# A change to a kernel

A Trainium2 kernel in raw Bass. Each change is traced through the code before it is run; then its result is given, and at the end why.

## The inputs

From the reference program:

~~~python
D_MODEL = 2048
BATCH = 1
SEQ = 256
DEPTH = 2
GRID_W = 64
CTX_LEN = 256
N_MIXERS = 2
N_RET_LAYERS = (DEPTH + 1) // 2
N_ATTN_LAYERS = DEPTH // 2
RET_HEADS = 8
RET_DK = D_MODEL // RET_HEADS
RET_DV = 2 * RET_DK
RET_CHUNK = 128
RET_QK_W = RET_HEADS * RET_DK
RET_V_W = RET_HEADS * RET_DV
RET_IN = 2 * RET_QK_W + 2 * RET_V_W
ATTN_HEADS = 16
ATTN_KV_HEADS = 4
ATTN_HEAD_DIM = D_MODEL // ATTN_HEADS
ATTN_GROUP = ATTN_HEADS // ATTN_KV_HEADS
WINDOW = 128
ATTN_BLOCK = 128
ATTN_Q_W = ATTN_HEADS * ATTN_HEAD_DIM
ATTN_KV_W = ATTN_KV_HEADS * ATTN_HEAD_DIM
ATTN_IN = 2 * ATTN_Q_W + 2 * ATTN_KV_W
ROPE_BASE = 10000.0
EPS = 1e-6
NEG_INF = -1e30
DEPTH_2 = 1
MEM_LEN = 256
HEAD_DIM = 128
MOBA_HEADS = 8
MOBA_BLOCK = 256
MOBA_TOPK = 3
MOBA_Q_CHUNK = 16
DIL_CONFIGS = ((128, 1), (512, 4), (2048, 16))
DIL_HEADS_PER_GROUP = 4
MEM_HEADS = 4
MEM_HEAD_DIM = 256
ROPE_THETA = 10000.0
RMS_EPS = 1e-6
NEG = -1e30
N_BRANCH = 3
W_A = MOBA_HEADS * HEAD_DIM
def setup_inputs(seed=0):
    out = dict(first_inputs(seed))
    for name, value in second_inputs(seed + 1).items():
        if name != "x":
            out[name + "_2"] = value
    return out
def setup_inputs(seed=0):
    import zlib
    import numpy as np
    out = dict(_drawn_inputs(seed))
    spreads = {}
    factors = {'ada_b': 5.337,
     'ret_norm_gain': 2.804,
     'attn_q_gain': 8.0,
     'attn_k_gain': 8.0,
     'attn_sink': 8.0,
     'norm_in_g_2': 6.421,
     'norm_mem_g_2': 8.0}
    for name, (base, spread) in spreads.items():
        noise = np.random.default_rng([zlib.crc32(name.encode()), seed]).standard_normal(out[name].shape)
        drawn = base * np.exp(spread * noise) if base else spread * noise
        out[name] = __import__('jax').numpy.asarray(drawn.astype(out[name].dtype))
    for name, factor in factors.items():
        out[name] = (out[name] * factor).astype(out[name].dtype)
    return out
~~~

## The kernel

This version passes the check below. Parts that the changes do not touch are left out, as marked.

~~~python
from contextlib import ExitStack
import numpy as np
import concourse.bass as bass
from concourse import mybir
F32, F32R, BF16 = mybir.dt.float32, mybir.dt.float32r, mybir.dt.bfloat16
ALU, ACT = mybir.AluOpType, mybir.ActivationFunctionType
AX = mybir.AxisListType
P = 128
D_MODEL = 2048
KT = D_MODEL // P
L = 256
T = 2 * L
DEPTH = 2
RET_HEADS, RET_DK, RET_DV = 8, 256, 512
# ... lines 15 to 34 left out
BANKS = 8
SLOTS = 4
# ... lines 37 to 39 left out
LAT, SIDE, BOTH = slice(0, L), slice(L, T), slice(0, T)
def columns(sizes):
    at, out = 0, {}
    for name, n in sizes:
        out[name] = (at, n)
        at += n
    return out, at
# ... lines 47 to 55 stand in the diff
    p = np.arange(P)
    t = np.arange(L)
    tables = np.zeros((P, TABLES_N), f32)
    def put(name, value):
        at, n = TABLES[name]
# ... lines 61 to 67 stand in the diff
        ang = pos.astype(f32) * inv[:, None]
        sign = np.where(p % (2 * half) < half, -1.0, 1.0).astype(f32)[:, None]
        return np.cos(ang).astype(f32), (np.sin(ang) * sign).astype(f32)
    row, col = np.broadcast_to(t // GRID_W, (P, L)), np.broadcast_to(t % GRID_W, (P, L))
    cr, sr = rope(row, 64)
    cc, sc = rope(col, 64)
    rope0 = np.concatenate([cr, cc, sr, sc], 1)
    rope1 = np.concatenate(rope(np.where(p[:, None] < HEAD // 2, row, col), 32), 1)
    rope2 = np.concatenate(rope(np.broadcast_to(t, (P, L)), 64), 1)
    i = p[:, None] + P * np.arange(2)[None, :]
    delta = i[:, :, None] - t[None, None, :]
    mask1 = np.zeros((P, 2, T), f32)
    mask1[:, :, :L] = np.where(np.abs(delta) <= WINDOW, 0.0, NEG)
    causal = np.where(delta >= 0, 0.0, NEG)
    dilated = [np.where((delta >= 0) & (delta <= w) & (delta % d == 0), 0.0, NEG) for w, d in DIL]
    mask2 = np.concatenate([causal.reshape(P, -1), np.stack(dilated, 2).reshape(P, -1)], 1)
# ... lines 84 to 103 stand in the diff
        for k in range(0, k_tiles, 8):
            out.append((what, name, 0, k, 8, n0, P))
    def ada(layer, n, chunks=range(4)):
        for c in chunks:
            out.append((("ada", layer, n), "ada_w", layer, 4 * c, 4, n * 2 * P, 2 * P))
    def values(what, name, n0, c):
        out.append((what, name, 0, 2 * c, 2, n0, 512))
    def beside(h, *slot):
        for layer, n, c in BESIDE[h].get(slot, ((), (), ()))[0]:
# ... lines 113 to 133 stand in the diff
            beside(h, "t", j)
        for j in range(4):
            tile(("g", h, j), "ret_w_in", 2 * RET_Q + RET_V + h * RET_DV + j * P)
            beside(h, "t", 4 + j)
        if h < RET_HEADS - 1:
            for c in range(8):
                values(("v", h + 1), "ret_w_in", 2 * RET_Q + (h + 1) * RET_DV, c)
                beside(h, "v", c)
        else:
            for n in (20, 21):
                ada(1, n)
        for n in range(KT // 2):
            out.append((("ret_out", h), "ret_w_out", 0, 4 * h, 4, n * 2 * P, 2 * P))
    for n in (22, 23):
        ada(1, n)
# ... lines 149 to 195 left out
CHUNKS = len(STREAM)
WHERE = {}
# ... lines 198 to 200 left out
RAW_USE = [b[0][0] == "ada" for b in STREAM]
SPLIT = [c for c in range(CHUNKS) if not RAW_USE[c]]
Q = [0]
# ... lines 204 to 206 left out
SLOT = [c % (WIDE if c < EARLY else SLOTS) for c in range(CHUNKS)]
# ... lines 208 to 212 left out
NEEDS = []
# ... lines 214 to 217 left out
class Signal:
    def __init__(self, sem, known):
        self.sem, self.known, self.n, self.values = sem, known, 0, {}
    def up(self, *what, by=1):
        self.n += by
        self.values[what] = self.n
        return self.sem, by
    def at(self, *what):
        return self.sem, self.known.get(what, 1)
    def now(self):
# ... lines 228 to 248 left out
    def up(self, *what):
        return self.sems[self.of(*what)], 1
    def at(self, *what):
        b, n = self.known.get(what, (0, 1))
        return self.sems[b], n
# ... lines 254 to 261 left out
class Signals:
    def __init__(self, nc, ctx, known):
        def sem(name):
            return ctx.enter_context(nc.semaphore(f"s_{name}"))
        self.hi, self.lo, self.mm = sem("hi"), sem("lo"), sem("mm")
        self.raw = [sem(f"raw{i}") for i in range(WIDE)]
        self.load = {name: sem(f"load_{name}") for name in LOADS}
        self.banks = Banks([sem(f"emptied{b}") for b in range(BANKS)], known.get("banks", {}))
# ... lines 270 to 274 left out
class Memory:
    def __init__(self, nc, ctx):
        def sb(name, shape, dt=F32):
            return ctx.enter_context(nc.sbuf_tensor(name, shape, dt))
        self.psum = [ctx.enter_context(nc.psum_tensor(f"bank{b}", [P, 512], F32)) for b in range(BANKS)]
# ... lines 280 to 282 left out
        self.res = sb("res", [P, KT, T])
        at = nc.sbuf_base
# ... lines 285 to 289 left out
        self.rstd = sb("rstd", [P, T])
# ... lines 291 to 293 left out
        self.tab = sb("tab", [P, TABLES_N])
# ... lines 295 to 301 left out
        def stage():
            at = [base]
            def place(name, shape, dt=F32, line=None):
# ... lines 305 to 311 left out
        at, sb = stage()
# ... lines 313 to 321 left out
        self.o_rstd = sb("o_rstd", [P, T])
        self.rope0 = sb("r_rope", [P, 4, L])
# ... lines 324 to 332 left out
        self.mem_k = self.qk[:, :, :].rearrange("p a (b c) -> p (a b) c", c=L)
        self.mem_v = self.g.rearrange("p (t a) b -> p t (a b)", t=2)
        self.mem_t = [self.s_ctx[:, j // 2, j % 2 * L:(j % 2 + 1) * L] for j in range(4)]
        self.h_t0 = [self.s_ctx[:, 0, :], self.s_ctx[:, 1, :], self.decay[:, 0, :], self.decay[:, 1, :]]
        at, sb = stage()
# ... lines 338 to 355 left out
        at, sb = stage()
# ... lines 357 to 377 left out
    def param(self, name, k=0, n=None):
        at, size = PARAMS[name]
        return self.par[:, at + k:at + k + n] if n else self.par[:, at:at + size]
    def table(self, name):
        at, size = TABLES[name]
        return self.tab[:, at:at + size]
def flat(x):
    return x.rearrange("p a b -> p (a b)")
def diff(m, mt, shift):
    at = TABLES["diff"][0] + DIFF0 - P * mt + shift
    return m.tab[:, at:at + L]
def sync_program(nc, m, s, d):
    sp = nc.sync
    sp.dma_start(m.par[:, :], d["params"]).then_inc(s.load["par"], 16)
    for c in range(CHUNKS):
        slot, before = SLOT[c], BEFORE[c]
        if before is not None and RAW_USE[before]:
            sp.wait_ge(s.mm, before + 1)
        elif before is not None:
            sp.wait_ge(s.lo, Q[before] + 1)
        sp.dma_start(m.raw[slot][:, :], d["stream"][c]).then_inc(s.raw[slot], 16)
    for k in range(0, KT, 4):
        sp.wait_ge(*s["final"].at(k + 3))
        sp.dma_start(d["out"][:, k:k + 4, :], m.res[:, k:k + 4, LAT]).then_inc(s.load["out"], 16)
    sp.wait_ge(s.load["out"], 16 * KT // 4)
# ... lines 403 to 409 stand in the diff
            pe.wait_ge(*banks.free(b))
        return m.psum[b]
    def weights(c):
        pe.wait_ge(s.lo, Q[c] + 1)
        return m.w_hi[Q[c] % SLOTS], m.w_lo[Q[c] % SLOTS]
# ... lines 415 to 419 left out
    def tile(what, cols, k_tiles=KT, k0=0, acts=None):
        xh, xl = acts or ((m.h_hi, m.h_lo) if what[0] in ("qk", "g") else (m.h2_hi, m.h2_lo))
        out = bank(*what)[:, 0:cols.stop - cols.start]
        for first in range(0, k_tiles, 8):
            if what == ("mk", 0):
                pe.wait_ge(*s["h_lo"].at("mem", first + 7))
            wh, wl = weights(FIRST[what] + first // 8)
            for k in range(first, first + 8):
                w = slice((k - first) * P, (k - first + 1) * P)
                mm = product(out, (wh[:, w], wl[:, w]), (xh[:, k0 + k, cols], xl[:, k0 + k, cols]),
                             k == 0, k == k_tiles - 1)
            mm.then_inc(s.mm, 1)
    def pair(what, c, cols, acts, k0=0):
# ... lines 433 to 453 left out
    def ada_chunk(layer, n, c):
# ... lines 455 to 463 left out
        if c == 3:
            banks.drop("ada", layer, n)
    def ada(layer, n):
        for c in range(4):
            ada_chunk(layer, n, c)
    def ada_turn(layer, n):
        out = bank("ada_t", layer, n)
        pe.wait_ge(*banks.at("ada", layer, n))
        part = m.part[GROUPS.index((layer, n)) % 2]
        for j in range(2):
            mm = pe.matmul(out[:, 2 * j:2 * j + 2], part[:, j * P:(j + 1) * P], ones_parts, start=True, stop=True)
        mm.then_inc(*s["ada_turned"].up(layer, n))
    def beside(h, *place):
        chunks, _, turned = BESIDE[h].get(place, ((), (), ()))
        for layer, n in turned:
            ada_turn(layer, n)
        for layer, n, c in chunks:
            ada_chunk(layer, n, c)
    def mean(what, cols):
        out = bank("mean", what)
        pe.wait_ge(*s["sq_sum"].at(what, KT - 1))
        pe.matmul(out[:, 0:cols.stop - cols.start], m.ones_mean[:, :], m.sq_sum[:, cols], start=True, stop=True
                  ).then_inc(*s["meaned"].up(what))
# ... lines 487 to 539 stand in the diff
        last = h == RET_HEADS - 1
        for j in range(4):
            tile(("qk", h, j), BOTH)
            beside(h, "t", j)
        for j in range(2):
            tile(("g", h, j), BOTH)
            beside(h, "t", 4 + j)
# ... lines 547 to 637 left out
        for n, tiles in enumerate(values):
# ... lines 639 to 750 left out
    for h in range(MEM_HEADS):
# ... lines 752 to 763 left out
        pe.wait_ge(s.load["kv_in"], 32)
        pe.wait_ge(*banks.at("me_q", h, 1))
        scores(("me", h), None, [(0, L, [(m.m_q[:, n, :], m.res[:, h * 2 + n, SIDE]) for n in range(2)])], L)
# ... lines 767 to 779 left out
    for n in range(KT):
        tile(("wo", n), SIDE)
    mean("x3", LAT)
def scalar_program(nc, m, s, d):
# ... lines 784 to 791 stand in the diff
            if n >= SLOTS:
                act.wait_ge(s.mm, SPLIT[n - SLOTS] + 1)
            act.activation(m.w_hi[n % SLOTS][:, :], m.raw[SLOT[raw]][:, :], ACT.Copy).then_inc(s.hi, 1)
    def ahead(what, n=2):
        weights_to(WHERE[what][n - 1])
    def done(what, n=2):
        act.wait_ge(s.mm, WHERE[what][n - 1] + 1)
    def psum(*what):
        return m.psum[banks.of(*what)]
    def square(what, k, x):
        if k == 0:
            act.activation(x[0], x[1], ACT.Square).then_inc(*s["squared"].up(what, 0))
            return
        if k > 2:
            act.wait_ge(*s["sq_sum"].at(what, k - 2))
        act.activation(x[0], x[1], ACT.Square).then_inc(*s["squared"].up(what, k))
    def sq_out(k, cols):
        return m.sq_sum[:, cols] if k == 0 else m.sq[k % 2][:, cols]
    def ada_part(layer, n):
        ahead(("ada", layer, n), 4)
        done(("ada", layer, n), 4)
        at = GROUPS.index((layer, n))
        if at >= 2:
            act.wait_ge(*s["ada_turned"].at(*GROUPS[at - 2]))
        act.activation(m.part[at % 2][:, :], psum("ada", layer, n)[:, 0:L], ACT.Copy).then_inc(*banks.up("ada", layer, n))
    def beside(h, *place):
        for layer, n in BESIDE[h].get(place, ((), (), ()))[1]:
            ada_part(layer, n)
    def root(what, meaned, out):
        act.wait_ge(*meaned)
        act.activation(out, psum(*what)[:, 0:out.shape[1]], ACT.Sqrt, bias=m.eps[:, 0:1]).then_inc(*banks.up(*what))
    def h_mods(layer, k, h_t):
        t = h_t[k % 4]
        act.wait_ge(*s["h_raw"].at(layer, k))
        act.wait_ge(*banks.at("ada_t", layer, k // 2))
        act.wait_ge(*banks.at("ada_t", layer, 8 + k // 2))
        for side, c in ((0, LAT), (1, SIDE)):
            act.activation(t[:, c], t[:, c], ACT.Identity, scale=m.mod[layer][:, KT + k, side:side + 1],
                           bias=m.mod[layer][:, k, side:side + 1]).then_inc(*s["h_mod"].up(layer, k, side))
# ... lines 831 to 833 left out
    def h_parts(layer, k, h_t):
        h_mods(layer, k, h_t)
        h_high(layer, k, h_t)
    def values(what, tiles, v, cols=slice(0, 512)):
        for t in range(tiles):
            act.activation(v[:, t, cols], psum(*what, t)[:, :], ACT.Copy).then_inc(*banks.up(*what, t))
    def tanh(what, out, cols=LAT):
        ahead(what)
        done(what)
        act.activation(out, psum(*what)[:, cols], ACT.Tanh, scale=0.5).then_inc(*s["tanh"].up(*what))
    def swap(what, out, x, half, source):
        act.wait_ge(*source)
        for p0 in range(0, P, 2 * half):
# ... lines 847 to 853 stand in the diff
    act.activation(m.cond_t[:, :, :], m.param("cond").rearrange("p (k b) -> p k b", b=2), ACT.Tanh, scale=0.5
                   ).then_inc(*s["cond_act"].up("tanh"))
    act.wait_ge(*s["dve_step"].at("logit"))
    act.activation(m.lt[1][:, :], m.lt[0][:, :], ACT.Exp).then_inc(*s["cond_act"].up("logit"))
    for k in range(KT):
# ... lines 859 to 919 stand in the diff
        for j in range(4):
            ahead(("qk", h, j))
            swap((h, j), m.tmp[j % 2], m.qk[:, j, LAT], 64, banks.at("qk", h, j))
            beside(h, "t", j)
        for mt in range(2):
            act.wait_ge(*s["decay_arg"].at(h, mt))
            act.activation(m.decay[:, mt, SIDE], m.decay[:, mt, SIDE], ACT.Exp)
            act.activation(m.decay[:, mt, LAT], diff(m, mt, L), ACT.Exp, scale=m.lg[:, fwd:fwd + 1])
            act.activation(m.tmp[mt][:, :], diff(m, mt, -L), ACT.Exp, scale=m.nlg[:, bwd:bwd + 1]
                           ).then_inc(*s["decay_exp"].up(h, mt))
        for j in range(3):
            tanh(("g", h, j), m.g[:, j, :], BOTH)
            beside(h, "t", 4 + j)
        def squares_of_head():
            for j in range(4):
                act.wait_ge(*s["o_out"].at(h, j))
                act.activation(m.qk[:, j, :], psum("o", h, j)[:, :], ACT.Square).then_inc(*s["o_squared"].up(h, j))
        def highs_of_head():
            for j in range(4):
                act.wait_ge(*s["o_normed"].at(h, j))
                act.activation(m.o_hi[:, j, :], m.g[:, j, :], ACT.Copy).then_inc(*s["o_hi"].up(h, j))
        if not last:
            tanh(("g", h, 3), m.g[:, 3, :], BOTH)
            beside(h, "t", 7)
# ... lines 944 to 953 stand in the diff
            squares_of_head()
            tanh(("g", h, 3), m.g[:, 3, :], BOTH)
            beside(h, "t", 7)
            root(("o_mean", h), s["o_meaned"].at(h), m.o_rstd[:, :])
            ada_part(1, 20)
            highs_of_head()
            ada_part(1, 21)
        for n in range(KT // 2):
            weights_to(FIRST["ret_out", h] + n)
            if last:
                for j in range(2):
                    k = 2 * n + j
                    act.wait_ge(*banks.at("ret_out", h, n, j))
                    square("x1", k, (sq_out(k, BOTH), m.res[:, k, :]))
    ada_part(1, 22)
    root(("mean", "x1"), s["meaned"].at("x1"), m.rstd[:, :])
    ada_part(1, 23)
    act.wait_ge(*s["added"].at("ret", RET_HEADS - 1))
    act.dma_start(m.rope1[:, :, :], d["rope1"].rearrange("p (a b) -> p a b", a=2)).then_inc(s.load["attn_tables"], 16)
    act.dma_start(m.mask1[:, :, :], d["mask1"].rearrange("p (a b) -> p a b", a=2)).then_inc(s.load["attn_tables"], 16)
# ... lines 974 to 985 left out
    def norm(what, i, x, before):
        if before:
            act.wait_ge(*s["roped"].at(*before))
# ... lines 989 to 1082 left out
    act.dma_start(m.rope2[:, :, :], d["rope2"].rearrange("p (a b) -> p a b", a=2)).then_inc(s.load["block_tables"], 16)
    act.dma_start(m.mask2[:, :], d["mask2"]).then_inc(s.load["block_tables"], 16)
# ... lines 1085 to 1153 left out
    for h in range(MEM_HEADS):
# ... lines 1155 to 1162 left out
        else:
# ... lines 1164 to 1166 left out
            act.wait_ge(s.load["kv_out"], 32)
            act.dma_start(m.res[:, 0:8, SIDE], d["mem_kv"][:, 0:8, :]).then_inc(s.load["kv_in"], 16)
            act.dma_start(m.res[:, 8:16, SIDE], d["mem_kv"][:, 8:16, :]).then_inc(s.load["kv_in"], 16)
# ... lines 1170 to 1173 left out
        act.wait_ge(s.load["kv_in"], 32)
# ... lines 1175 to 1182 left out
    def gate(p, name, j, before):
        if before:
            act.wait_ge(*s["merged"].at(*before))
        ahead((name, p, j))
        done((name, p, j))
        act.activation(m.sig[j], psum(name, p, j)[:, LAT], ACT.Tanh, scale=0.5).then_inc(*banks.up(name, p, j))
    act.wait_ge(*s["y_lo"].at("me", MEM_HEADS - 1, 1))
    for p in range(KT // 2):
        weights_to(FIRST["pb", p])
        for j in range(2):
            gate(p, "gb", j, (p - 1, "gm", j) if p else None)
        for j in range(2):
            weights_to(FIRST["pa", p, j])
            gate(p, "ga", j, (p, "gb", j))
            weights_to(FIRST["pm", p, j])
            gate(p, "gm", j, (p, "ga", j))
            act.wait_ge(*s["merged"].at(p, "gm", j))
            act.activation(m.h2_hi[:, 2 * p + j, SIDE], m.merged[j], ACT.Copy).then_inc(*s["m_hi"].up(2 * p + j))
    for n in range(KT):
        ahead(("wo", n))
        act.wait_ge(*banks.at("wo", n))
        square("x3", n, (sq_out(n, LAT), m.res[:, n, LAT]))
    root(("mean", "x3"), s["meaned"].at("x3"), m.rstd[:, LAT])
def vector_program(nc, m, s):
    dve = nc.vector
# ... lines 1208 to 1215 stand in the diff
            slot = n % SLOTS
            dve.tensor_tensor(m.w_lo[slot][:, :], m.raw[SLOT[raw]][:, :], m.w_hi[slot][:, :].bitcast(F32), ALU.subtract
                              ).then_inc(s.lo, 1)
    def ahead(what, n=2):
        weights_to(WHERE[what][n - 1])
    def done(what, n=2):
        dve.wait_ge(s.mm, WHERE[what][n - 1] + 1)
    def psum(*what):
        return m.psum[banks.of(*what)]
    def add_square(what, k, cols):
        if k == 0:
            return
        dve.wait_ge(*s["squared"].at(what, k))
        if k > 1:
            dve.wait_ge(*s["sq_sum"].at(what, k - 1))
        dve.tensor_tensor(m.sq_sum[:, cols], m.sq_sum[:, cols], m.sq[k % 2][:, cols], ALU.add
                          ).then_inc(*s["sq_sum"].up(what, k))
    def ada_add(layer, n):
        dve.wait_ge(*s["ada_turned"].at(layer, n))
        for j in range(2):
            k, x = 2 * n + j, psum("ada_t", layer, n)[:, 2 * j:2 * j + 2]
            if KT <= k < 2 * KT:
                i = dve.tensor_scalar(m.mod[layer][:, k, :], x, m.bias1[:, layer, k - KT:k - KT + 1],
                                      m.param(f"gain{layer}", k - KT, 1), ALU.add, op1=ALU.mult)
            else:
                i = dve.tensor_scalar(m.mod[layer][:, k, :], x, m.param(f"ada_b{layer}", k, 1), None, ALU.add)
        i.then_inc(*banks.up("ada_t", layer, n))
    def beside(h, *place):
        for layer, n in BESIDE[h].get(place, ((), (), ()))[2]:
            ada_add(layer, n)
    def reciprocal(what, x, key):
        dve.wait_ge(*banks.at(*what))
        dve.reciprocal(x, x).then_inc(*s["rstd"].up(*key))
    def h_raws(layer, c, h_t):
        if c >= 2:
            dve.wait_ge(*s["h_lo"].at(layer, 2 * c - 3))
        for k in (2 * c, 2 * c + 1):
            dve.tensor_tensor(h_t[k % 4], m.res[:, k, :], m.rstd[:, :], ALU.mult).then_inc(*s["h_raw"].up(layer, k))
# ... lines 1254 to 1259 left out
    def rotate(what, x, swapped, cos, sin, own):
# ... lines 1261 to 1264 left out
        dve.wait_ge(*step.now())
        dve.tensor_tensor(x, x, swapped, ALU.add).then_inc(*s["roped"].up(*what))
    def silu(what, g, cols=LAT):
# ... lines 1268 to 1274 left out
    dve.wait_ge(s.load["par"], 16)
# ... lines 1276 to 1279 left out
    dve.wait_ge(*step.now())
    dve.tensor_scalar(m.cond[:, :, 0:2], m.cond_t[:, :, :], 0.5, None, ALU.mult).then_inc(*s["cond_done"].up())
    weights_to(0)
    logit = m.param("logit")
    lt = [x[:, :] for x in m.lt]
    dve.tensor_scalar(lt[0], logit, -1.0, None, ALU.mult).then_inc(*step.up())
    dve.wait_ge(*step.now())
# ... lines 1287 to 1289 left out
    dve.wait_ge(*step.now())
    dve.reciprocal(lt[0], lt[0]).then_inc(*step.up())
    dve.wait_ge(*step.now())
    dve.tensor_tensor(lt[0], lt[0], lt[1], ALU.mult).then_inc(*step.up())
    dve.wait_ge(*step.now())
    dve.tensor_tensor(lt[2], lt[0], lt[0], ALU.mult).then_inc(*step.up())
    dve.wait_ge(*step.now())
    dve.tensor_scalar(lt[3], lt[2], 1.0 / (2 * LOG1P_TERMS - 1), None, ALU.mult).then_inc(*step.up())
    for n in range(LOG1P_TERMS - 2, 0, -1):
        dve.wait_ge(*step.now())
        dve.scalar_tensor_tensor(out=lt[3], in0=lt[3], scalar=1.0 / (2 * n + 1), in1=lt[2], op0=ALU.add, op1=ALU.mult
                                 ).then_inc(*step.up())
    dve.wait_ge(*step.now())
    dve.tensor_scalar(lt[3], lt[3], 1.0, -2.0, ALU.add, op1=ALU.mult).then_inc(*step.up())
    dve.wait_ge(*step.now())
    dve.tensor_tensor(lt[3], lt[3], lt[0], ALU.mult).then_inc(*step.up())
    dve.wait_ge(*step.now())
    dve.scalar_tensor_tensor(out=m.lg[:, :], in0=logit, scalar=0.0, in1=lt[3], op0=ALU.min, op1=ALU.add
# ... lines 1308 to 1314 stand in the diff
    for layer in range(DEPTH):
        i = dve.tensor_scalar(m.bias1[:, layer, :], m.param(f"ada_b{layer}", KT, KT), 1.0, None, ALU.add)
    i.then_inc(*step.up("bias1"))
    for k in range(KT):
        add_square("mem", k, SIDE)
# ... lines 1320 to 1326 stand in the diff
        if i:
            dve.wait_ge(*s["h_lo"].at("mem", ks[0] - 1))
        for k in ks:
            dve.scalar_tensor_tensor(out=m.mem_t[k % 4], in0=m.mem_raw[:, k, :], scalar=m.param("mem_gain", k, 1),
                                     in1=m.rstd[:, SIDE], op0=ALU.mult, op1=ALU.mult).then_inc(*s["h_raw"].up("mem", k))
        for k in ks:
# ... lines 1333 to 1380 stand in the diff
        for side in sides:
            cols = (LAT, SIDE)[side]
            i = dve.scalar_tensor_tensor(out=m.res[:, tile, cols], in0=psum(*what)[:, cols],
                                         scalar=m.mod[layer][:, 2 * KT + tile, side:side + 1], in1=m.res[:, tile, cols],
                                         op0=ALU.mult, op1=ALU.add)
        i.then_inc(*banks.up(*what))
    for h in range(RET_HEADS):
        last = h == RET_HEADS - 1
        fwd, bwd = h, h + RET_HEADS
        for j in range(4):
            what = ("qk", h, j)
            ahead(what)
            done(what)
            dve.tensor_scalar(m.qk[:, j, :], psum(*what)[:, :], RET_DK ** -0.5 if j < 2 else 1.0, None, ALU.mult
                              ).then_inc(*banks.up(*what))
            rotate((h, j), m.qk[:, j, LAT], m.tmp[j % 2][:, :], m.rope0[:, j % 2, :], m.rope0[:, 2 + j % 2, :],
                   banks.at(*what))
            beside(h, "t", j)
        for mt in range(2):
            dve.wait_ge(*s["roped"].at(h, 2 + mt))
            dve.tensor_scalar(m.tmp[mt][:, :], diff(m, mt, 0), m.nlg[:, bwd:bwd + 1], None, ALU.mult).then_inc(*step.up())
            dve.wait_ge(*step.now())
            dve.scalar_tensor_tensor(out=m.decay[:, mt, SIDE], in0=diff(m, mt, 0), scalar=m.lg[:, fwd:fwd + 1],
# ... lines 1404 to 1408 left out
        for j in range(2):
            silu(("g", h, j), m.g[:, j, :], BOTH)
            beside(h, "t", 4 + j)
        dve.wait_ge(*s["scored"].at(h, "ctx"))
        for mt in range(2):
            dve.wait_ge(*s["decay"].at(h, mt))
            dve.tensor_tensor(m.s_ctx[:, mt, :], psum("s", h, mt)[:, :], m.decay[:, mt, :], ALU.mult
                              ).then_inc(*banks.up("s", h, mt))
        dve.wait_ge(*s["scored"].at(h, "lat"))
        dve.tensor_tensor(m.s_lat[:, :, :], psum("s", h, 2)[:, :].rearrange("p (a b) -> p a b", a=2),
                          m.decay[:, :, SIDE], ALU.mult).then_inc(*banks.up("s", h, 2))
        def gated_of_head(j):
            dve.wait_ge(*banks.at("g", h, j))
            dve.wait_ge(*s["o_squared"].at(h, j))
            dve.scalar_tensor_tensor(out=m.g[:, j, :], in0=psum("o", h, j)[:, :],
                                     scalar=m.half_gain[:, 4 * h + j:4 * h + j + 1], in1=m.g[:, j, :],
                                     op0=ALU.mult, op1=ALU.mult).then_inc(*banks.up("o", h, j))
        def sums_of_head():
            dve.wait_ge(*s["o_squared"].at(h, 3))
            dve.tensor_tensor(m.qk[:, 0:4:2, :], m.qk[:, 0:4:2, :], m.qk[:, 1:4:2, :], ALU.add).then_inc(*step.up())
# ... lines 1429 to 1435 stand in the diff
                dve.tensor_tensor(m.g[:, j, :], m.g[:, j, :], m.o_rstd[:, :], ALU.mult).then_inc(*s["o_normed"].up(h, j))
            for j in range(4):
                dve.wait_ge(*s["o_hi"].at(h, j))
                dve.tensor_tensor(m.o_lo[:, j, :], m.g[:, j, :], m.o_hi[:, j, :].bitcast(F32), ALU.subtract
                                  ).then_inc(*s["o_lo"].up(h, j))
        silu(("g", h, 2), m.g[:, 2, :], BOTH)
        beside(h, "t", 6)
        if not last:
            silu(("g", h, 3), m.g[:, 3, :], BOTH)
            beside(h, "t", 7)
            sums_of_head()
            for j in range(4):
                gated_of_head(j)
            for c in range(8):
# ... lines 1450 to 1455 stand in the diff
            sums_of_head()
            for j in range(3):
                gated_of_head(j)
            silu(("g", h, 3), m.g[:, 3, :], BOTH)
# ... lines 1460 to 1465 stand in the diff
            ada_add(1, 20)
        for n in range(KT // 2):
            weights_to(FIRST["ret_out", h] + n)
            dve.wait_ge(s.mm, FIRST["ret_out", h] + n + 1)
# ... lines 1470 to 1473 left out
            if last:
                for j in range(2):
                    add_square("x1", 2 * n + j, BOTH)
    ada_add(1, 21)
    reciprocal(("mean", "x1"), m.rstd[:, :], ("x1",))
    dve.wait_ge(*s["rstd"].at("x1"))
    dve.memset(m.ones_head[:, :], 1.0 / HEAD).then_inc(*s["added"].up("ret", RET_HEADS - 1))
    dve.tensor_scalar(m.gains[:, 0:1], m.param("q_gain"), HEAD ** -0.5, None, ALU.mult)
    dve.tensor_copy(m.gains[:, 1:2], m.param("k_gain")).then_inc(*step.up("gains"))
    h_raws(1, 0, m.h_t1)
    h_lows(1, 0, m.h_t1)
    ada_add(1, 22)
    ada_add(1, 23)
# ... lines 1487 to 1491 left out
    dve.wait_ge(s.load["attn_tables"], 32)
    dve.wait_ge(*step.at("gains"))
    dve.wait_ge(*banks.at("ada_t", 1, 23))
    def tile_in(what, x, cols=LAT):
        ahead(what)
        done(what)
        dve.tensor_copy(x, psum(*what)[:, 0:cols.stop - cols.start]).then_inc(*banks.up(*what))
    def norm(what, i, x, latent, gain):
        dve.wait_ge(*banks.at("norm", *what))
        dve.reciprocal(m.nrstd[i][:, :], m.nrstd[i][:, :]).then_inc(*s["n_rstd"].up(*what))
# ... lines 1502 to 1512 left out
    def softmax(what, x, width, numbers, mask, sink):
# ... lines 1514 to 1526 left out
        dve.wait_ge(*step.now())
        if sink is not None:
            dve.tensor_scalar(top, top, sink, None, ALU.max).then_inc(*step.up())
            dve.wait_ge(*step.now())
        dve.tensor_scalar(neg, top, -1.0, None, ALU.mult).then_inc(*s["shifted"].up(*what))
        dve.wait_ge(*s["exped"].at(*what))
        if sink is not None:
            dve.tensor_tensor(total, total, es, ALU.add).then_inc(*step.up())
            dve.wait_ge(*step.now())
        dve.reciprocal(inv, total).then_inc(*step.up())
        dve.wait_ge(*step.now())
# ... lines 1538 to 1558 left out
    for kv in range(ATTN_KV):
# ... lines 1560 to 1562 left out
        dve.tensor_copy(m.sinks[:, :], m.param("sink", kv * GROUP, GROUP)).then_inc(*s["sink_set"].up(kv))
# ... lines 1564 to 1602 left out
    dve.wait_ge(*s["rstd"].at("x2"))
    def h2_parts(c):
        for k in (2 * c, 2 * c + 1):
            dve.scalar_tensor_tensor(out=m.h_t2[k % 6], in0=m.res[:, k, LAT], scalar=m.param("in_gain", k, 1),
                                     in1=m.rstd[:, LAT], op0=ALU.mult, op1=ALU.mult).then_inc(*s["h_raw"].up(2, k))
# ... lines 1608 to 1618 left out
    dve.wait_ge(s.load["block_tables"], 32)
# ... lines 1620 to 1622 left out
    def scaled_in(what, x, scale):
        ahead(what)
        done(what)
        dve.tensor_scalar(x, psum(*what)[:, LAT], scale, None, ALU.mult).then_inc(*banks.up(*what))
# ... lines 1627 to 1669 left out
    def gate(p, name, j, of, first, before):
        z, what, key = m.sig[j], (name, p, j), (p, name, j)
# ... lines 1672 to 1678 left out
        else:
            dve.wait_ge(*s["merged"].at(*before))
# ... lines 1681 to 1695 left out
    for n in range(KT):
        ahead(("wo", n))
        done(("wo", n))
        dve.tensor_tensor(m.res[:, n, LAT], psum("wo", n)[:, LAT], m.res[:, n, LAT], ALU.add).then_inc(*banks.up("wo", n))
        add_square("x3", n, LAT)
    reciprocal(("mean", "x3"), m.rstd[:, LAT], ("x3",))
    dve.wait_ge(*s["rstd"].at("x3"))
    for k in range(KT):
        dve.scalar_tensor_tensor(out=m.res[:, k, LAT], in0=m.res[:, k, LAT], scalar=m.param("final_gain", k, 1),
                                 in1=m.rstd[:, LAT], op0=ALU.mult, op1=ALU.mult).then_inc(*s["final"].up(k))
# ... lines 1706 to 1714 left out
def kernel(**inputs):
    import concourse.bacc as bacc
    from concourse.bass_utils import run_bass_kernel_spmd
    w = {k: np.asarray(v) for k, v in inputs.items()}
    stream = np.empty((CHUNKS, P, CHUNK), np.float32)
    for c, (_, name, layer, k0, nk, n0, nn) in enumerate(STREAM):
        block = w[name][layer][k0 * P:(k0 + nk) * P, n0:n0 + nn]
        stream[c].reshape(P, nk, nn)[...] = block.reshape(nk, P, nn).transpose(1, 0, 2)
    def features(v):
        return np.asarray(v).reshape(-1, P).T
    def every(v):
        return np.broadcast_to(np.asarray(v).reshape(1, -1), (P, np.size(v)))
    def tokens(x):
        return np.asarray(x)[0].T.reshape(KT, P, L).transpose(1, 0, 2)
    small = {
        "gain0": features(w["norm_gain"][0]), "gain1": features(w["norm_gain"][1]),
        "ada_b0": features(w["ada_b"][0]), "ada_b1": features(w["ada_b"][1]),
        "ret_gain": features(w["ret_norm_gain"][0]), "q_gain": features(w["attn_q_gain"][0]),
        "k_gain": features(w["attn_k_gain"][0]), "sink": every(w["attn_sink"][0]),
# ... lines 1734 to 1740 stand in the diff
              "mem_in": np.ascontiguousarray(tokens(w["mem_2"])), **shape_constants()}
    def program(known):
        nc = bacc.Bacc("TRN2", target_bir_lowering=False, num_devices=1, dynamic_dma_scratch_size=1024)
        d = {k: nc.dram_tensor(k, a.shape, mybir.dt.from_np(a.dtype), kind="ExternalInput").ap() for k, a in arrays.items()}
        d["out"] = nc.dram_tensor("out", (P, KT, L), F32, kind="ExternalOutput").ap()
        d["mem_kv"] = nc.dram_tensor("mem_kv", (P, KT, L), F32, kind="Internal").ap()
        return nc, build(nc, d, known)
    _, known = program({})
# ... lines 1749 to 1751 left out
    return np.ascontiguousarray(got.transpose(1, 0, 2).reshape(D_MODEL, L).T)[None]
~~~

## The check

Each version is built for the chip and then run in the instruction-level simulator with its race detector on. The run must end, and the outputs must be finite and agree with the reference within bounds. A version can fail by a data race, a semaphore race, a deadlock, NaN or inf, wrong values, a read of memory that it has not written, or a refusal by the build. The simulator fills memory that was never written with NaN and refuses most reads of bytes that still belong to an earlier tile.

## Change 1, to the kernel above

~~~diff
--- before.py
+++ after.py
@@ -47,9 +47,9 @@
 PARAMS, PARAMS_N = columns([
     ("gain0", KT), ("gain1", KT), ("ada_b0", MOD_TILES), ("ada_b1", MOD_TILES), ("ret_gain", RET_V // P),
     ("q_gain", 1), ("k_gain", 1), ("sink", ATTN_HEADS), ("logit", 2 * RET_HEADS), ("cond", 2 * KT),
-    ("in_gain", KT), ("mem_gain", KT), ("final_gain", KT)])
+    ("in_gain", KT), ("mem_gain", KT), ("final_gain", KT), ("sum_parts", 2)])
 DIFF0 = 384
-TABLES, TABLES_N = columns([("diff", 896), ("ident", P), ("sum_parts", 2)])
+TABLES, TABLES_N = columns([("diff", 896), ("ident", P)])
 MASK2_N = 2 * L + 2 * N_DIL * L
 def shape_constants():
     f32 = np.float32
@@ -61,7 +61,6 @@
         tables[:, at:at + n] = value
     put("diff", np.arange(896)[None, :] - DIFF0 - p[:, None])
     put("ident", np.eye(P))
-    put("sum_parts", np.stack([p % 32 == 0, p % 32 == 1], 1))
     def rope(pos, half):
         n2 = f32(half)
         inv = f32(ROPE_BASE) ** (-(p % half).astype(f32) / n2)
@@ -84,20 +83,27 @@
     c = np.ascontiguousarray
     return {"tables": tables, "rope0": c(rope0, f32), "rope1": c(rope1, f32), "rope2": c(rope2, f32),
             "mask1": c(mask1.reshape(P, -1).astype(mybir.dt.np(BF16))), "mask2": c(mask2.astype(mybir.dt.np(BF16)))}
-def modulation_beside(h):
-    places = [("t", i) for i in range(8)] + [("v", i) for i in range(8) if h < RET_HEADS - 1] + [("end",)]
-    groups = [(0, n) for n in range(16, 24)] if h == 0 else [(1, n) for n in range(3 * h - 3, min(3 * h, 20))]
+def modulation_beside(places, groups):
     chunks = [(layer, n, c) for layer, n in groups for c in range(4)]
     out, ended = {}, []
-    for place in places:
-        now = [chunks.pop(0) for _ in range(min(2 if h == 0 else 1, len(chunks)))]
+    for place, count in places + [(("end",), 0)]:
+        now = [chunks.pop(0) for _ in range(min(count, len(chunks)))]
         turned, ended = ended, [(layer, n) for layer, n, c in now if c == 3]
         out[place] = now, ended, turned
     assert not chunks and not ended
     return out
-BESIDE = [modulation_beside(h) for h in range(RET_HEADS)]
-FIRST_GROUPS, MEM_GROUPS, LAST_GROUPS = (0, 8, 1, 9), (2, 10, 3, 11), (5, 13)
-MV_GROUPS, V_GROUPS = ({3: 4, 7: 12}, {}), {0: 6, 1: 14, 2: 7, 3: 15}
+def places_of_head(tiles, chunks):
+    return [(("t", i), n) for i, n in enumerate(tiles)] + [(("v", i), n) for i, n in enumerate(chunks)]
+FIRST_GROUPS = (0, 8)
+BESIDE = {"start": modulation_beside(
+    [(("mk", i), n) for i, n in enumerate((2, 2, 3, 2, 3, 2, 2, 3))]
+    + [(("mv", i // 4, 2 * (i % 4) + 1), n) for i, n in enumerate((2, 2, 3, 2, 2, 3, 2, 5))]
+    + [(("v", i), n) for i, n in enumerate((3, 3, 3, 3, 2, 2, 0, 0))],
+    [(0, n) for i in range(1, 8) for n in (i, 8 + i)])}
+BESIDE[0] = modulation_beside(places_of_head((2, 2, 3, 2, 3, 2, 3, 2), (2, 2, 2, 2, 2, 2, 1, 0)), [(0, n) for n in range(16, 24)])
+for _h in range(1, RET_HEADS):
+    BESIDE[_h] = modulation_beside(places_of_head((1,) * 8, (1,) * 8 if _h < RET_HEADS - 1 else ()),
+                                   [(1, n) for n in range(3 * _h - 3, min(3 * _h, 20))])
 def stream_order():
     out = []
     def tile(what, name, n0, k_tiles=KT):
@@ -113,21 +119,16 @@
             ada(layer, n, (c,))
     for n in FIRST_GROUPS:
         ada(0, n)
-    for i in range(4):
-        tile(("mk", 2 * i), "w_mem_kv_2", 2 * i * P)
-        tile(("mk", 2 * i + 1), "w_mem_kv_2", (2 * i + 1) * P)
-        ada(0, MEM_GROUPS[i])
+    for n in range(8):
+        tile(("mk", n), "w_mem_kv_2", n * P)
+        beside("start", "mk", n)
     for n in range(2):
         for c in range(8):
             values(("mv", n), "w_mem_kv_2", W_M + n * 512, c)
-            if c in MV_GROUPS[n]:
-                ada(0, MV_GROUPS[n][c])
-    for n in LAST_GROUPS:
-        ada(0, n)
+            beside("start", "mv", n, c)
     for c in range(8):
         values(("v", 0), "ret_w_in", 2 * RET_Q, c)
-        if c in V_GROUPS:
-            ada(0, V_GROUPS[c])
+        beside("start", "v", c)
     for h in range(RET_HEADS):
         for j in range(4):
             tile(("qk", h, j), "ret_w_in", j // 2 * RET_Q + h * RET_DK + j % 2 * P)
@@ -403,7 +404,7 @@
 def tensor_program(nc, m, s):
     pe = nc.tensor
     banks = s.banks
-    ident, ones_parts = m.table("ident"), m.table("sum_parts")
+    ident, ones_parts = m.table("ident"), m.param("sum_parts")
     def bank(*what):
         b = banks.take(*what)
         if banks.times[b] > 1:
@@ -487,53 +488,30 @@
     pe.wait_ge(*s["cond_done"].at())
     ada(0, 0)
     ada(0, 8)
-    pe.wait_ge(*s["tables_set"].at())
     ada_turn(0, 0)
     mean("mem", SIDE)
-    ada(0, 1)
     ada_turn(0, 8)
-    ada(0, 9)
-    ada_turn(0, 1)
-    before = 9
-    for i in range(4):
-        tile(("mk", 2 * i), SIDE)
-        ada_turn(0, before)
-        tile(("mk", 2 * i + 1), SIDE)
-        ada(0, MEM_GROUPS[i])
-        before = MEM_GROUPS[i]
+    for n in range(8):
+        tile(("mk", n), SIDE)
+        beside("start", "mk", n)
     for n in range(2):
         outs = values_banks(("mv", n), 2)
         for t in range(2):
             banks.hold("mv", n, t)
         for c in range(8):
             values_chunk(("mv", n), outs, c)
-            if c == 0 and n == 0:
-                ada_turn(0, before)
-            if c in MV_GROUPS[n]:
-                ada(0, MV_GROUPS[n][c])
+            beside("start", "mv", n, c)
             if c == 3 and n == 0:
                 mean("x0", BOTH)
-            if c == 4 and n == 0:
-                ada_turn(0, MV_GROUPS[0][3])
-            if c == 0 and n == 1:
-                ada_turn(0, MV_GROUPS[0][7])
         for t in range(2):
             banks.drop("mv", n, t)
-    for n in LAST_GROUPS:
-        ada(0, n)
     outs = values_banks(("v", 0), 4)
     for t in range(4):
         banks.hold("v", 0, t)
     for c in range(8):
         pe.wait_ge(*s["h_lo"].at(0, 2 * c + 1))
         values_chunk(("v", 0), outs, c)
-        if c == 0:
-            for n in LAST_GROUPS:
-                ada_turn(0, n)
-        if c - 1 in V_GROUPS:
-            ada_turn(0, V_GROUPS[c - 1])
-        if c in V_GROUPS:
-            ada(0, V_GROUPS[c])
+        beside("start", "v", c)
     for t in range(4):
         banks.drop("v", 0, t)
     for h in range(RET_HEADS):
@@ -784,8 +762,8 @@
     act = nc.scalar
     banks = s.banks
     split = [0]
-    def weights_to(c):
-        while split[0] < min(Q[c] + SLOTS, len(SPLIT)) and NEEDS[SPLIT[split[0]]] <= c:
+    def weights_to(c, count=SLOTS):
+        while split[0] < min(Q[c] + count, len(SPLIT)) and NEEDS[SPLIT[split[0]]] <= c:
             n, raw = split[0], SPLIT[split[0]]
             split[0] += 1
             act.wait_ge(s.raw[SLOT[raw]], 16 * USE[raw])
@@ -847,7 +825,6 @@
             act.activation(out[p0:p0 + half], x[p0 + half:p0 + 2 * half], ACT.Copy)
             i = act.activation(out[p0 + half:p0 + 2 * half], x[p0:p0 + half], ACT.Copy)
         i.then_inc(*s["swapped"].up(*what))
-    act.dma_start(m.tab[:, :], d["tables"]).then_inc(s.load["tab"], 16)
     for i in range(4):
         act.dma_start(m.mem_raw[:, 4 * i:4 * i + 4, :], d["mem_in"][:, 4 * i:4 * i + 4, :]).then_inc(s.load[f"mem_in{i}"], 16)
     act.wait_ge(s.load["par"], 16)
@@ -859,61 +836,69 @@
         if k % 4 == 0:
             act.wait_ge(s.load[f"mem_in{k // 4}"], 16)
         square("mem", k, (sq_out(k, SIDE), m.mem_raw[:, k, :]))
-    for i in range(4):
+    def tokens_in(i):
         act.dma_start(m.res[:, 4 * i:4 * i + 4, :], d["tokens_in"][:, 4 * i:4 * i + 4, :]).then_inc(s.load[f"tok{i}"], 16)
-    act.dma_start(m.rope0[:, :, :], d["rope0"].rearrange("p (a b) -> p a b", a=4)).then_inc(s.load["rope0"], 16)
+    def x0_squares(i):
+        if i % 2 == 0:
+            act.wait_ge(s.load[f"tok{i // 2}"], 16)
+        for k in (2 * i, 2 * i + 1):
+            square("x0", k, (sq_out(k, BOTH), m.res[:, k, :]))
     ada_part(0, 0)
+    root(("mean", "mem"), s["meaned"].at("mem"), m.rstd[:, SIDE])
+    tokens_in(0)
     ada_part(0, 8)
-    root(("mean", "mem"), s["meaned"].at("mem"), m.rstd[:, SIDE])
-    ada_part(0, 1)
     for k in range(KT):
         act.wait_ge(*s["h_raw"].at("mem", k))
         act.activation(m.h2_hi[:, k, SIDE], m.mem_t[k % 4], ACT.Copy).then_inc(*s["h_hi"].up("mem", k))
         if k == 7:
-            ada_part(0, 9)
-    for i in range(4):
-        for j in range(2):
-            ahead(("mk", 2 * i + j))
-            if j == 0:
-                act.wait_ge(s.load[f"tok{i}"], 16)
-            for k in (4 * i + 2 * j, 4 * i + 2 * j + 1):
-                square("x0", k, (sq_out(k, BOTH), m.res[:, k, :]))
-        ada_part(0, MEM_GROUPS[i])
+            weights_to(WHERE["mk", 0][0], 1)
+    for n in range(8):
+        ahead(("mk", n))
+        if n % 2:
+            if n < 7:
+                tokens_in((n + 1) // 2)
+        if n:
+            x0_squares(n - 1)
+        beside("start", "mk", n)
     for n in range(2):
         for c in range(8):
             weights_to(WHERE["mv", n][c])
+            if n == 0 and c == 1:
+                x0_squares(7)
+            if n == 1 and c == 7:
+                for k in range(4):
+                    h_mods(0, k, m.h_t0)
+            if (n, c) != (1, 7):
+                beside("start", "mv", n, c)
             if n == 0 and c == 3:
-                ada_part(0, MV_GROUPS[0][3])
                 root(("mean", "x0"), s["meaned"].at("x0"), m.rstd[:, :])
-        if n == 1:
-            for k in range(4):
-                h_mods(0, k, m.h_t0)
         act.wait_ge(s.mm, WHERE["mv", n][7] + 1)
         if n == 1:
             h_high(0, 0, m.h_t0)
             h_high(0, 1, m.h_t0)
         values(("mv", n), 2, m.mem_v, slice(512 * n, 512 * n + 512))
-        if n == 0:
-            ada_part(0, MV_GROUPS[0][7])
-    act.wait_ge(*banks.at("mk", 7))
-    act.wait_ge(*banks.at("mv", 1, 1))
-    act.dma_start(d["mem_kv"][:, 0:8, :], m.mem_k).then_inc(s.load["kv_out"], 16)
-    act.dma_start(d["mem_kv"][:, 8:16, :].rearrange("p (t a) b -> p t (a b)", t=2), m.mem_v).then_inc(s.load["kv_out"], 16)
-    for n in LAST_GROUPS:
-        ada_part(0, n)
+    beside("start", "mv", 1, 7)
     for c in range(8):
+        weights_to(WHERE["v", 0][c])
         if c == 0:
             h_high(0, 2, m.h_t0)
             h_high(0, 3, m.h_t0)
         elif c < 7:
             h_parts(0, 2 * c + 2, m.h_t0)
             h_parts(0, 2 * c + 3, m.h_t0)
-        weights_to(WHERE["v", 0][c])
-        if c in V_GROUPS:
-            ada_part(0, V_GROUPS[c])
+        beside("start", "v", c)
+        if c == 2:
+            act.dma_start(m.tab[:, :], d["tables"]).then_inc(s.load["tab"], 16)
+            act.dma_start(m.rope0[:, :, :], d["rope0"].rearrange("p (a b) -> p a b", a=4)).then_inc(s.load["rope0"], 16)
+            act.wait_ge(*banks.at("mk", 7))
+            act.wait_ge(*banks.at("mv", 1, 1))
+            act.dma_start(d["mem_kv"][:, 0:8, :], m.mem_k).then_inc(s.load["kv_out"], 16)
+            act.dma_start(d["mem_kv"][:, 8:16, :].rearrange("p (t a) b -> p t (a b)", t=2), m.mem_v
+                          ).then_inc(s.load["kv_out"], 16)
     act.wait_ge(s.mm, WHERE["v", 0][7] + 1)
     values(("v", 0), 4, m.v)
     act.wait_ge(s.load["kv_out"], 32)
+    act.wait_ge(s.load["tab"], 16)
     for h in range(RET_HEADS):
         last = h == RET_HEADS - 1
         fwd, bwd = h, h + RET_HEADS
@@ -944,10 +929,11 @@
             squares_of_head()
             for c in range(8):
                 weights_to(WHERE["v", h + 1][c])
+                if c == 2:
+                    highs_of_head()
                 beside(h, "v", c)
                 if c == 1:
                     root(("o_mean", h), s["o_meaned"].at(h), m.o_rstd[:, :])
-                    highs_of_head()
             act.wait_ge(s.mm, WHERE["v", h + 1][7] + 1)
             values(("v", h + 1), 4, m.v)
         else:
@@ -1208,8 +1194,8 @@
     banks = s.banks
     step = s["dve_step"]
     split = [0]
-    def weights_to(c):
-        while split[0] < min(Q[c] + SLOTS, len(SPLIT)) and NEEDS[SPLIT[split[0]]] <= c:
+    def weights_to(c, count=SLOTS):
+        while split[0] < min(Q[c] + count, len(SPLIT)) and NEEDS[SPLIT[split[0]]] <= c:
             n, raw = split[0], SPLIT[split[0]]
             split[0] += 1
             dve.wait_ge(s.hi, n + 1)
@@ -1308,7 +1294,6 @@
                              ).then_inc(*step.up())
     dve.wait_ge(*step.now())
     dve.tensor_scalar(m.nlg[:, :], m.lg[:, :], -1.0, None, ALU.mult).then_inc(*step.up("nlg"))
-    dve.wait_ge(s.load["tab"], 16)
     dve.memset(m.ones_mean[:, :], 1.0 / D_MODEL)
     dve.memset(m.ones_dv[:, :], 1.0 / RET_DV)
     dve.tensor_scalar(m.half_gain[:, :], m.param("ret_gain"), 0.5, None, ALU.mult).then_inc(*s["tables_set"].up())
@@ -1320,7 +1305,6 @@
     dve.wait_ge(*step.at("bias1"))
     ada_add(0, 0)
     reciprocal(("mean", "mem"), m.rstd[:, SIDE], ("mem",))
-    ada_add(0, 8)
     dve.wait_ge(*s["rstd"].at("mem"))
     for i in range(4):
         ks = range(4 * i, 4 * i + 4)
@@ -1333,48 +1317,39 @@
             dve.wait_ge(*s["h_hi"].at("mem", k))
             dve.tensor_tensor(m.h2_lo[:, k, SIDE], m.mem_t[k % 4], m.h2_hi[:, k, SIDE].bitcast(F32), ALU.subtract
                               ).then_inc(*s["h_lo"].up("mem", k))
-        if i == 2:
-            ada_add(0, 1)
-    before = 9
-    for i in range(4):
-        for j in range(2):
-            what = ("mk", 2 * i + j)
-            ahead(what)
-            for k in (4 * i + 2 * j, 4 * i + 2 * j + 1):
+        if i == 1:
+            weights_to(WHERE["mk", 0][0], 1)
+    ada_add(0, 8)
+    for n in range(8):
+        ahead(("mk", n))
+        if n:
+            for k in (2 * n - 2, 2 * n - 1):
                 add_square("x0", k, BOTH)
-            done(what)
-            dve.tensor_copy(m.mem_k[:, 2 * i + j, :], psum(*what)[:, LAT]).then_inc(*banks.up(*what))
-            if j == 0:
-                ada_add(0, before)
-                before = MEM_GROUPS[i]
-        ahead(("ada", 0, before), 4)
+        done(("mk", n))
+        dve.tensor_copy(m.mem_k[:, n, :], psum("mk", n)[:, LAT]).then_inc(*banks.up("mk", n))
+        beside("start", "mk", n)
     for n in range(2):
         for c in range(8):
             weights_to(WHERE["mv", n][c])
-            if c == 0 and n == 0:
-                ada_add(0, before)
-            if c == 3 and n == 0:
-                reciprocal(("mean", "x0"), m.rstd[:, :], ("x0",))
-            if c == 4 and n == 0:
-                ada_add(0, MV_GROUPS[0][3])
-            if c == 0 and n == 1:
-                ada_add(0, MV_GROUPS[0][7])
-            if c == 2 and n == 1:
+            if n == 0 and c == 1:
+                for k in (KT - 2, KT - 1):
+                    add_square("x0", k, BOTH)
+            if (n, c) == (1, 3):
                 dve.wait_ge(*s["rstd"].at("x0"))
                 h_raws(0, 0, m.h_t0)
                 h_raws(0, 1, m.h_t0)
+            beside("start", "mv", n, c)
+            if n == 0 and c == 3:
+                reciprocal(("mean", "x0"), m.rstd[:, :], ("x0",))
     h_lows(0, 0, m.h_t0)
     for c in range(8):
+        weights_to(WHERE["v", 0][c])
         if c < 7:
             h_lows(0, c + 1, m.h_t0)
         if c < 6:
             h_raws(0, c + 2, m.h_t0)
-        weights_to(WHERE["v", 0][c])
-        if c == 0:
-            for n in LAST_GROUPS:
-                ada_add(0, n)
-        if c - 1 in V_GROUPS:
-            ada_add(0, V_GROUPS[c - 1])
+        beside("start", "v", c)
+    dve.wait_ge(s.load["tab"], 16)
     dve.wait_ge(s.load["kv_out"], 32)
     dve.wait_ge(s.load["rope0"], 16)
     def add_out(what, tile, sides, layer):
@@ -1429,7 +1404,6 @@
             dve.wait_ge(*step.now())
             dve.tensor_tensor(m.qk[:, 0, :], m.qk[:, 0, :], m.qk[:, 2, :], ALU.add).then_inc(*s["o_summed"].up(h))
         def normed_of_head():
-            reciprocal(("o_mean", h), m.o_rstd[:, :], ("o", h))
             dve.wait_ge(*s["rstd"].at("o", h))
             dve.wait_ge(*banks.at("o", h, 3))
             for j in range(4):
@@ -1450,6 +1424,8 @@
                 weights_to(WHERE["v", h + 1][c])
                 beside(h, "v", c)
                 if c == 1:
+                    reciprocal(("o_mean", h), m.o_rstd[:, :], ("o", h))
+                if c == 2:
                     normed_of_head()
             beside(h, "end")
         else:
@@ -1460,6 +1436,7 @@
             beside(h, "t", 7)
             gated_of_head(3)
             ahead(("ada", 1, 20), 4)
+            reciprocal(("o_mean", h), m.o_rstd[:, :], ("o", h))
             normed_of_head()
             beside(h, "end")
             ahead(("ada", 1, 21), 4)
@@ -1734,7 +1711,8 @@
         "logit": every(np.concatenate([w["ret_decay_logit_fwd"][0], w["ret_decay_logit_bwd"][0]])),
         "cond": np.stack([features(w["c"][0]), features(w["c_ctx"])], 2).reshape(P, -1),
         "in_gain": features(w["norm_in_g_2"][0]), "mem_gain": features(w["norm_mem_g_2"]),
-        "final_gain": features(w["norm_final_g_2"])}
+        "final_gain": features(w["norm_final_g_2"]),
+        "sum_parts": np.stack([np.arange(P) % 32 == 0, np.arange(P) % 32 == 1], 1)}
     params = np.concatenate([small[n] for n in PARAMS], 1).astype(np.float32, copy=False)
     arrays = {"stream": stream, "params": np.ascontiguousarray(params),
               "tokens_in": np.ascontiguousarray(np.concatenate([tokens(w["x"]), tokens(w["ctx"])], 2)),
~~~

### Trace

1. The diff, hunk by hunk.
- PARAMS gains `sum_parts` (2 columns) and TABLES loses it, so `m.par` is +2 columns and `m.tab` is -2.
- `modulation_beside(places, groups)` takes explicit counts; `BESIDE["start"]` is new and the head entries are rebuilt.
- `stream_order` emits ada chunks at `mk`, `mv` and `v` places.
- PE: `ones_parts` comes from `m.param`; `tables_set` wait removed; turns now go through `beside("start", ...)`.
- ACT: `weights_to` gets `count`; the tab and rope0 DMAs move to v chunk 2; token DMAs are staggered; x0 squares, `h_mods` and ada parts are re-placed; `kv_out` stores move; a `tab` wait is added before the heads; `highs_of_head` moves to c == 2.
- DVE: `weights_to` likewise; the `tab` wait moves; `ada_add` goes through `beside`; the `o_mean` reciprocal is split from `normed_of_head`.
- Host: `sum_parts` is built in `small`.

2. `sum_parts`. The host stacks `p % 32 == 0` and `p % 32 == 1` into (128, 2), and `.astype(np.float32)` converts the concatenation. Does PE read it only after the load? PE passes `pe.wait_ge(*s["cond_done"].at())`; DVE raises that after `dve.wait_ge(s.load["par"], 16)`. The bytes are present. The combined column count is unchanged: +2 and -2 fp32 columns.

3. The removed `tables_set` wait. `mean("mem", SIDE)` reads `m.ones_mean`, written by DVE `memset`. PE waits for `sq_sum` at ("mem", 15), an increment DVE makes after the memsets and the later `bias1` instruction. The Trainium skill states VectorE's queue is strict FIFO, so PE's wait for that later DVE increment covers the memset. Nothing printed makes this read early.

4. The late tab load. Readers of `diff` are ACT and DVE in the head loop. ACT has `act.wait_ge(s.load["tab"], 16)` before it, and DVE has the same after the v loop. rope0 is waited for too. These close.

5. Token DMAs. `tokens_in(0)` is issued after the mem root; i = 1, 2, 3 at n = 1, 3, 5. `x0_squares(2)` runs at n = 3 and waits for tok1, issued at n = 1; `x0_squares(4)` at n = 5 waits for tok2, issued at n = 3; `x0_squares(6)` at n = 7 waits for tok3, issued at n = 5. Each DMA precedes its wait. The first x0 square overwrites `sq_sum` only after the root waited for `meaned` "mem", so PE's read is over.

6. `BESIDE["start"]` by hand. The groups are (0,1), (0,9), (0,2), (0,10), ..., (0,7), (0,15): 14 groups, 56 chunks.
- Cumulative at mk 0..7: 2, 4, 7, 9, 12, 14, 16, 19.
- At mv (0,1), (0,3), (0,5), (0,7), (1,1), (1,3), (1,5), (1,7): 21, 23, 26, 28, 30, 33, 35, 40.
- At v 0..7: 43, 46, 49, 52, 54, 56, 56, 56.
The builder's `assert not chunks and not ended` holds.

7. Each group ends where the running total reaches 4, 8, ..., 56, and is turned at the next place.
- (0,1) ends mk1, turned mk2; (0,9) turned mk4; (0,2) mk5; (0,10) mk7.
- (0,3) turned mv(0,3); (0,11) mv(0,7); (0,4) mv(1,1); (0,12) mv(1,5).
- (0,5) ends at 36 and (0,13) at 40, both in mv(1,7), turned v0.
- (0,6) ends at 44 in v1, turned v2; (0,14) ends at 48 in v2, turned v3.
- (0,7) ends at 52 in v3, turned v4; (0,15) ends at 56 in v5, turned v6.

8. Are the turned values available where `h_mods` needs them? It waits for `banks.at("ada_t", layer, k // 2)` and `banks.at("ada_t", layer, 8 + k // 2)`.
- k = 0..3 at mv(1,7) need groups 0, 8, 1, 9: turned by mk4.
- v1, k = 4, 5: groups 2, 10, ready since mk7.
- v2, k = 6, 7: groups 3, 11, ready since mv(0,7).
- v3, k = 8, 9: groups 4, 12, ready since mv(1,5).
- v4, k = 10, 11: groups 5, 13, ready at v0.
- v5, k = 12, 13: groups 6, 14, ready at v3.
- v6, k = 14, 15: groups 7, 15; group 15 is turned only at v6 itself. This place needs the order inside the trip.

9. The v6 trip on each engine.
PE waits for `h_lo` (0, 13), runs `values_chunk` 6, then `beside("start", "v", 6)` issues `ada_turn(0, 15)`. Its input `banks.at("ada", 0, 15)` comes from ACT's `ada_part` at v5. PE can get through this and raises `ada_turned` (0, 15).
ACT runs `weights_to`, then `h_parts(0, 14, ...)`. `h_mods(0, 14)` waits for `banks.at("ada_t", 0, 15)`, since 8 + 14 // 2 = 15.
That signal is raised only by DVE's `ada_add(0, 15)`, at `i.then_inc(*banks.up("ada_t", layer, n))`.
DVE, in trip c = 6:
after `weights_to`, `if c < 7: h_lows(0, c + 1, m.h_t0)` comes next, that is `h_lows(0, 7)`; `h_raws` is skipped as c < 6 fails; only then `beside("start", "v", c)` with `ada_add(0, 15)`.

10. Does `h_lows(0, 7)` really block? Its body is left out. Its calls are c = 0..7 and PE asks `h_lo` at (0, 2 * c + 1) for every chunk, so call 7 must produce k = 14 and 15. Those lows are the tile minus its high copy, which ACT's `h_high` writes after `h_mods`, as in `h_parts`. A correct subtraction therefore waits for ACT's high of k = 14. The cycle is: DVE `h_lows(0, 7)` waits for ACT `h_high(0, 14)`; ACT's `h_mods(0, 14)` ahead of it waits for `ada_t` (0, 15); that comes from DVE `ada_add(0, 15)`, queued behind `h_lows(0, 7)`.

11. Could another increment meet ACT's wait? `banks.at` gives one bank's `emptied` semaphore and a recorded count. The increment for this use is DVE's alone, and a later use of that bank needs `pe.wait_ge(*banks.free(b))` first. PE also stops at chunk 7 on `h_lo` (0, 15). No release exists.

12. The earlier code put group 15's `ada_add` at c = 4 (`c - 1 in V_GROUPS`, V_GROUPS[3] = 15), two trips before `h_lows(0, 7)`. The new table moved it to v6, so the margin is gone. At c = 5 the same check is clean: `h_lows(0, 6)` needs groups 6 and 14, added at v2 and v3.

13. Remaining places. The early `weights_to(..., 1)` prefetch is matched: ACT at k == 7, DVE after i == 1, both with the same index. In the heads, DVE's `reciprocal` at c == 1 follows ACT's root at c == 1, and `normed_of_head` and `highs_of_head` are both at c == 2. These lie beyond the stop anyway.

14. Weighing. No race or bad read was found before the v loop. The cycle of step 9 depends on program order in two queues, so it holds on every schedule. The forecast is a hang in the last trips of the first value projection, before head 0 begins.

Verdict before the run: it deadlocks (chance of passing: 4 in 100).

### Result

The version deadlocked.

~~~text
DeadlockException: Deadlock detected!
simulate(): machine quiescent with 12 timeline(s) still parked — deadlock:
  Core 0: DVE waits for ACT, ACT waits for DVE.
  Core 0: DVE is stuck at I-27596 (TensorTensor, kernel.py:1244): s_h_hi (Sem148) is 30 and must be >= 31. ACT I-23454 (Activation, kernel.py:811) would add 1, but comes 2 instructions after I-23451, where ACT is stuck; 33 more instructions would add to it.
  Core 0: ACT is stuck at I-23451 (Activation, kernel.py:807): s_emptied1 (Sem128) is 7 and must be >= 8. DVE I-27601 (TensorScalarPtr, kernel.py:1224) would add 1, but comes 3 instructions after I-27596, where DVE is stuck; 105 more instructions would add to it.
  Core 0: PE is stuck at I-3185 (EventSemaphore, just before kernel.py:418): s_h_lo (Sem149) is 30 and must be >= 32. DVE I-27596 (TensorTensor, kernel.py:1244) would add 1, but DVE is stuck at it; 33 more instructions would add to 
~~~

## Trying a fix

Steps 9 and 10 found this: DVE I-27596 is `h_lows(0, 7)`, `s_h_hi` 30 of 31; ACT I-23451 is `h_mods(0, 14)`, `s_emptied1` 7 of 8; `ada_add(0, 15)`, I-27601, stands behind. Trip v6 must add before the low. PE's line is cut.

~~~diff
--- before.py
+++ after.py
@@ -1345,9 +1345,9 @@
     for c in range(8):
         weights_to(WHERE["v", 0][c])
+        beside("start", "v", c)
         if c < 7:
             h_lows(0, c + 1, m.h_t0)
         if c < 6:
             h_raws(0, c + 2, m.h_t0)
-        beside("start", "v", c)
     dve.wait_ge(s.load["tab"], 16)
     dve.wait_ge(s.load["kv_out"], 32)
~~~

In trip c the turn needs only `h_lo` (0, 2 * c + 1), produced by the previous trip, and ACT's part from an earlier place, whose `h_raw` inputs already exist. Thus `ada_add(0, 15)` can run and free `h_mods(0, 14)`. Stream order, bank order and space stay as they were. The risk is an unseen fault after the old stop: the late tables, the `kv_out` store or the changed head order. The printed head trips trace clean, which outweighs it. Chance of passing: 87 in 100.

The patched version passed the check.

The run confirms that the cycle is gone; it was not run on a chip. The patch cures the fault, though only trip 6 needed it. The call moves in all eight trips, but DVE's instruction order changes only in the five that have a turn: 0, 2, 3, 4 and 6. In trips 0, 2, 3 and 4 `h_lows` and `h_raws` now stand behind the wait for PE's turn without need. "Trip v6 must add before the low" is too strong: the add has only to stand behind `h_lows(0, 6)` and ahead of `h_lows(0, 7)`, which the end of trip 5 would give as well. "Needs only `h_lo`" is false: PE also waits at `pe.wait_ge(s.lo, Q[c] + 1)` and `banks.free(b)`. The lines that fill `NEEDS` and the body of `values_chunk` are left out, so it is the run, not the printed code, that shows those waits to be met.

## Why change 1 failed

The rule comes from the code and the message: a wait must not depend on an increment queued behind it on the same engine, whether directly or through another engine. Before the change `V_GROUPS` put the add of group 15 two trips ahead of `h_lows(0, 7)`, so the order inside a trip did not matter. The Trainium skill calls the ScalarE and VectorE queues strict FIFO, so a chip would hang too; not run.

The trace in hindsight. The trace's forecast was right. Steps 8 to 10 decided it, and they hold: the place of group 15, then the order inside trip 6 on DVE and ACT. PE's stop matches step 11. Step 10 inferred the wait inside `h_lows` from a left-out body, and the message settles it. Step 3 rests on the skill's strict FIFO: PE's wait for a later DVE increment covers the `memset`. The failing run does not name that read, and the patched version's pass in the simulator says nothing of the chip. Step 4 checked `diff` and rope0 but left `ident`, also in the late table load, unexamined; the patched version passed with that load as the change placed it.

To carry over. When a table re-places producer work among the trips of a loop, find the place of every group on each engine. Check that its increment is queued ahead of every wait on the same engine that depends on it, directly or through another engine, in that trip or an earlier one.
